# Two-layer trunk: modulated conv and pooling mixer, then top-two expert routing

A Trainium2 kernel in Tile, and a series of changes to it. Each change is traced through the code, then its result is given.

Each of the two layers runs a mixer (gated convolution, pooling and an output product) and then a mixture of 32 experts with two chosen per token. `route` normalises the tokens, ranks the experts, and gathers token columns into `XTp` by one-hot matmuls; between these steps `fill` advances the `ada_gen` generators, whose closing work `flush` runs. `experts` takes 16 pairs of experts through gate, up, down and scatter matmuls and adds the results into `xs`, while `overflow` handles experts with more than `CAP` tokens inside a `tc.If`. PSUM is shared out as 2 + 2 + 1 + 3 one-bank slots in `psA`, `psB`, `psT` and `psD`, and weights stream through 14 ring slots and a few spare tags. Tracked reads and writes order the engines, slots pass from tile to tile when the last access ends, and inside `tc.manual_schedule` the listed engines also keep the order of the code.

## The inputs

The reference program's inputs, by name, type and shape:

~~~text
x: float32 [1, 256, 1024]
c: float32 [1, 1024]
mixer_norm_g: float32 [2, 1024]
w_ada: float32 [2, 1024, 6144]
b_ada: float32 [2, 6144]
w_in: float32 [2, 1024, 3584]
conv_w: float32 [2, 31, 512]
conv_b: float32 [2, 512]
conv_ln_g: float32 [2, 512]
conv_ln_b: float32 [2, 512]
w_conv_out: float32 [2, 512, 1024]
b_conv_out: float32 [2, 1024]
pool_w: float32 [2, 4, 128, 256]
pool_scale: float32 [2, 1024]
w_out: float32 [2, 1024, 1024]
ffn_norm_g: float32 [2, 1024]
w_router_group: float32 [2, 1024, 4]
b_router_group: float32 [2, 4]
w_router_expert: float32 [2, 1024, 32]
b_router_expert: float32 [2, 32]
w_expert_gate: float32 [2, 32, 1024, 256]
w_expert_up: float32 [2, 32, 1024, 256]
w_expert_down: float32 [2, 32, 256, 1024]
final_norm_g: float32 [1024]
~~~

## The kernel

This version passes the check below. Parts that the changes do not touch are left out, as marked.

~~~python
from contextlib import ExitStack
import concourse.bass as bass
import concourse.tile as tile
from concourse import mybir
from concourse._compat import with_exitstack
F32 = mybir.dt.float32
F32R = mybir.dt.float32r
BF = mybir.dt.bfloat16
I32 = mybir.dt.int32
U32 = mybir.dt.uint32
AF = mybir.ActivationFunctionType
OP = mybir.AluOpType
AX = mybir.AxisListType
E = mybir.EngineType
PSUM = bass.MemoryType.PSUM
P = 128
D = 1024
KC = D // P
SEQ = 256
TT = SEQ // P
DEPTH = 2
DCONV = 512
CONV_K = 31
WINDOWS = (2, 4, 8, 16)
NG = 4
EPG = 8
NE = NG * EPG
DE = 256
EPS = 1e-6
CAP = 64
SPC = 256
NCHUNK = SEQ * 2 // SPC
LAST = SEQ * 2 - CAP
RING = 14
SPARE = {"X0": ("mixers", 84), "wh": ("mixers", 84), "hT": ("mixers", 24), "bigA": ("routed", 84), "bigB": ("routed", 84)}
RC = 8 + NE
BIG = 3.0e38
LEAD = 2
START = {0: ((0, 0), 0, 1, 4, 2, 5, 3, 6, 7, (0, 1), (1, 0), (1, 1)),
         1: ((0, 0), (0, 1), 0, 1, 4, 2, 5, 3, 6, 7, (1, 0), (1, 1))}
DIV_DVE = {0, 1, 2, 3}
FILL = (12, 24)
TAPS1, TAPS2 = 7, 6
ON_DVE = {2, 4, 6, 8, 30, 32, 34, 35, 36, 38}
@with_exitstack
def trunk(ctx, tc, x, c, mixer_norm_g, w_ada, b_ada, w_in, conv_w, conv_b, conv_ln_g, conv_ln_b,
# ... lines 47 to 50 left out
    cst = ctx.enter_context(tc.tile_pool(name="cst", bufs=1))
    ring = ctx.enter_context(tc.tile_pool(name="ring", bufs=RING))
    work = ctx.enter_context(tc.tile_pool(name="work", bufs=1))
    two = ctx.enter_context(tc.tile_pool(name="two", bufs=2))
    psA = ctx.enter_context(tc.tile_pool(name="psA", bufs=2, space=PSUM))
    psB = ctx.enter_context(tc.tile_pool(name="psB", bufs=2, space=PSUM))
    psT = ctx.enter_context(tc.tile_pool(name="psT", bufs=1, space=PSUM))
    psD = ctx.enter_context(tc.tile_pool(name="psD", bufs=3, space=PSUM))
    def pa(shape):
        return psA.tile(shape, F32, name="pa", tag="pa")
    def pb(shape):
        return psB.tile(shape, F32, name="pb", tag="pb")
    def pt(shape):
        return psT.tile(shape, F32, name="pt", tag="pt")
    def pd(shape):
        return psD.tile(shape, F32, name="pd", tag="pd")
# ... lines 67 to 72 left out
    state = {"issued": 0, "mixers": -1, "routed": -1}
    def plan(key, src, shape, q=None):
        stream.append((key, src, shape, q))
    def trickle():
# ... lines 77 to 79 left out
    def room(key, q):
        if sum(k not in finished for k in held) < RING:
            held[key] = 1
            return ring.tile([P, 2048], F32, name="wt", tag="wt")
        if q is not None:
            for tag, (when, last) in SPARE.items():
                if state[when] >= key[1] and q < last and spare.get(tag) in (None, *finished):
                    spare[tag] = key
                    return work.tile([P, 2048], F32, name="wx", tag=tag)
    def issue():
        while state["issued"] < len(stream):
            key, src, (a, b), q = stream[state["issued"]]
            t = room(key, q)
            if t is None:
                return
            v = t[:, :a * b].rearrange("p (a b) -> p a b", b=b)
            if isinstance(src, tuple):
                v = v.rearrange("p (i k) h -> p i k h", i=2)
                for i, sr in enumerate(src):
                    nc.sync.dma_start(out=v[:, i], in_=sr)
            else:
                nc.sync.dma_start(out=v, in_=src)
            tiles[key] = v
            state["issued"] += 1
            trickle()
    def need(*keys):
        return [tiles[k] for k in keys]
    def done(key):
        finished.add(key)
        issue()
    def plan_ada(l, m, part=range(4)):
        v = w_ada[l].rearrange("(p k) n -> p k n", k=KC)
        for i in part:
# ... lines 113 to 167 left out
    cT = cst.tile([P, KC], F32, name="cT")
    nc.scalar.dma_start(out=cT, in_=c[0].rearrange("(p k) -> p k", k=KC))
    xs = cst.tile([P, TT, D], F32, name="xs")
    for tt in range(TT):
        nc.scalar.dma_start(out=xs[:, tt, :], in_=x[0, tt * P:(tt + 1) * P, :])
    idc = cst.tile([P, P + 4], F32, name="idc")
    ident = idc[:, 2:P + 2]
    ones = cst.tile([P, P], F32, name="ones")
    tri = cst.tile([P, P], BF, name="tri")
    onesb = cst.tile([P, P], BF, name="onesb")
    Q = cst.tile([P, 2, P], F32, name="Q")
    jmp = work.tile([P, P], I32, name="jmp", tag="xn")
# ... lines 180 to 187 left out
    io64 = cst.tile([P, NE], F32, name="io64")
    ioq = cst.tile([P, NE // 2, 2], F32, name="ioq")
    iob = cst.tile([P, NE // 2], F32, name="iob")
    iog = cst.tile([P, NG, EPG], F32, name="iog")
    io32 = cst.tile([P, NE], F32, name="io32")
    io256 = cst.tile([P, SPC], F32, name="io256")
# ... lines 194 to 200 left out
    mhalf = cst.tile([P, 2], F32, name="mhalf")
    nc.vector.memset(mhalf, -0.5)
    deps = cst.tile([P, 1], F32, name="deps")
    nc.vector.memset(deps, EPS)
    rc16 = cst.tile([P, 4, 16], F32, name="rc16")
    io16 = cst.tile([P, 16], F32, name="io16")
# ... lines 207 to 211 left out
    cact = cst.tile([P, KC], F32, name="cact")
    cb = cst.tile([P, KC, 32], F32, name="cb")
    nc.scalar.activation(cact, cT, AF.Silu)
    nc.vector.tensor_copy(cb, cact[:, :, None].to_broadcast([P, KC, 32]))
    L = [{} for _ in range(DEPTH)]
    def small_ada(l):
        s = L[l]
        s["bcol"] = cst.tile([P, 6, KC], F32, name=f"bcol{l}")
        small.append((s["bcol"], b_ada[l].rearrange("(m p k) -> p m k", p=P, k=KC)))
        for nm, v in (("mg", mixer_norm_g), ("fg", ffn_norm_g)):
            s[nm] = cst.tile([P, KC], F32, name=f"{nm}{l}")
            small.append((s[nm], v[l].rearrange("(p k) -> p k", k=KC)))
        for nm in ("A1", "B1", "A2", "B2"):
            s[nm] = cst.tile([P, KC], F32, name=f"{nm}{l}")
    def small_mix(l):
        s = L[l]
        rt = work.tile([P, 2 * P + D], F32, name="rows", tag="hT")
        rows = rt[:, :2 * P].rearrange("p (a c) -> p a c", c=P)
        nc.gpsimd.memset(rows, 0.0)
        s["brow"] = rt[:, 2 * P:]
        for z in (0, 64):
            small.append((s["brow"][z:z + 1, :], b_ada[l:l + 1, 2 * D:3 * D]))
        small.append((rows[:124, 0, :], conv_w[l].rearrange("k (j c) -> (k j) c", c=P)))
        o = 0
        for v in (conv_b, conv_ln_g, conv_ln_b, b_conv_out, pool_scale):
            n = v.shape[1] // P
            small.append((rows[o:o + n, 1, :], v[l].rearrange("(j c) -> j c", c=P)))
            o += n
        s["wr"] = wr = work.tile([P, KC, RC], F32, name="wr")
        nc.gpsimd.memset(wr, 0.0)
        small.append((wr[:, :, :NG], w_router_group[l].rearrange("(p k) g -> p k g", k=KC)))
        small.append((wr[:, :, EPG:], w_router_expert[l].rearrange("(p k) g -> p k g", k=KC)))
        s["br"] = work.tile([P, RC], F32, name="br")
        nc.gpsimd.memset(s["br"], -BIG)
        small.append((s["br"][:, :NG], b_router_group[l:l + 1, :].to_broadcast([P, NG])))
        small.append((s["br"][:, EPG:], b_router_expert[l:l + 1, :].to_broadcast([P, NE])))
        s["rows"] = rows
    def vec_cols(l):
# ... lines 250 to 253 left out
        col = work.tile([P, 152], F32, name="cols")
# ... lines 255 to 258 left out
        s["bo"], s["ps"] = (col[:, i:i + 8] for i in (136, 144))
    def halves(v, h):
        return v.rearrange("p (m k) -> p m k", k=KC)[:, :, 4 * h:4 * h + 4]
    pending = []
    def flush(keep=None):
        held = []
        while pending:
            m, f = pending.pop(0)
            if m == keep:
                held.append((m, f))
            else:
                f()
        pending.extend(held)
    def ada_gen(l, m):
# ... lines 273 to 275 left out
        for i in range(4):
            w, = need(("ada", l, m, i))
            for a in range(2):
                for h in range(2):
                    j = 64 * h + 32 * a
                    nc.tensor.matmul(ps[j:j + 32, :], cb[:, 2 * i + a, :], halves(w[:, a, :], h),
                                     start=i == 0, stop=i == 3)
                    yield
            done(("ada", l, m, i))
        part = two.tile([P, 512], F32, name="part", bufs=3)
        nc.scalar.copy(part, ps)
        def bias(eng):
            pv = part.rearrange("p (m k) -> p m k", k=4)
            for h in range(2):
                r = slice(64 * h, 64 * h + 1)
                eng.tensor_tensor(pv[r], pv[r], halves(s["brow"][r], h), op=OP.add)
        if m == 2:
            bias(nc.gpsimd)
        def fin():
            if row:
                if m == 5:
                    bias(nc.vector)
                s["g1" if m == 2 else "g2"] = g = work.tile([P, D], F32, name="gb")
                for h in range(2):
                    p = pd([P, 512])
                    nc.tensor.matmul(p, Q[:, h, :], part, start=True, stop=True)
                    nc.scalar.copy(halves(g, h), p)
                return
            p = (pt if m in (0, 3) else pd)([P, 4, P])
            pk = part.rearrange("p (m k) -> p k m", k=4)
            for k in range(4):
                nc.tensor.transpose(p[:, k, :], pk[:, k, :], ident)
# ... lines 308 to 314 left out
        pending.append((m, fin))
    def square(tt, h, dst, ss):
        hs = slice(h * 512, (h + 1) * 512)
        nc.scalar.activation(dst[:, hs], xs[:, tt, hs], AF.Square, scale=float(D) ** -0.5, accum_out=ss[:, h:h + 1])
    def rms_scale(tt, ss):
        sm = two.tile([P, 1], F32, name="sm")
        nc.vector.scalar_tensor_tensor(sm, ss[:, 0:1], ss[:, 1:2], deps, op0=OP.add, op1=OP.add)
        rs = two.tile([P, 1], F32, name="rs", bufs=4)
        nc.gpsimd.tensor_tensor(rs, sm, mhalf[:, :1], op=OP.pow)
        return rs
# ... lines 325 to 328 left out
    def mixer(l, mix, norm, g1):
        s = L[l]
        xn, rss = norm
        hT = [work.tile([P, KC, SEQ], F32R, name="hhl", tag=t) for t in ("bigA", "bigB")]
# ... lines 333 to 341 left out
        def modulate(kp):
            if kp % 2 == 0:
                st["ft"] = (mix, work)[kp // 2].tile([P, 4, SEQ], F32, name="hf", tag=("acc", "t1")[kp // 2])
            f = st["f", kp] = st["ft"][:, 2 * (kp % 2):2 * (kp % 2) + 2, :]
            for kk in range(2):
# ... lines 347 to 350 left out
                else:
                    nc.vector.tensor_scalar(f[:, kk, :], hps[kp][:, kk, :], s["A1"][:, k:k + 1], s["B1"][:, k:k + 1],
                                            op0=OP.mult, op1=OP.add)
        def divide(kp):
            f = st["f", kp]
            ks = slice(2 * kp, 2 * kp + 2)
# ... lines 357 to 359 left out
        vpad = work.tile([P, 4, 30 + SEQ], F32, name="vpad")
        upad = work.tile([P, 4, 16 + SEQ], F32, name="upad", tag="gb")
# ... lines 362 to 365 left out
        bufs = [tuple(work.tile([P, 2, 1024], F32R, name=nm, tag=tag) for nm, tag in pair)
                for pair in ((("whi0", "wh"), ("wlo0", "wl0")), (("whi1", "xn"), ("wlo1", "wl1")))]
        sp = {}
        def do_split(n, hf):
# ... lines 370 to 373 left out
            if n == 19 and hf == 0:
                bufs.append(tuple(work.tile([P, 2, 1024], F32R, name=nm, tag=tag)
# ... lines 376 to 404 left out
        def evac(n):
            if n < 4:
                js = slice(n & 2, (n & 2) + 2)
                if n % 2 == 0:
                    nc.scalar.activation(sg[:, js, :], st["ps"][0], AF.Sigmoid)
                else:
                    nc.vector.tensor_tensor(vpad[:, js, 30:], st["ps"][0], sg[:, js, :], op=OP.mult)
            elif n % 2:
                g = groups[n // 2]
                for bp in range(2):
                    p = st["ps"][bp]
                    if g == 2:
                        nc.scalar.copy(upad[:, 2 * bp:2 * bp + 2, 16:], p)
                    else:
                        o = ((g - 3) % 2) * 4 + 2 * bp
                        nc.scalar.activation(st["ga" if g < 5 else "mixed"][:, o:o + 2, :], p, AF.Sigmoid)
# ... lines 421 to 440 left out
        def pool_sum(i):
            if i == 0:
                st["pw"] = work.tile([P, 7, n16], F32, name="pw", tag="hT")
# ... lines 444 to 447 left out
        def pool_mean(i):
            if i == 0:
                st["pooled"] = work.tile([P, 4, SEQ], F32, name="pooled", tag="t1")
# ... lines 451 to 466 left out
        def total(src):
            t = two.tile([P, 2, SEQ], F32, name="lt", tag="part", bufs=3)
# ... lines 469 to 471 left out
        def ln_a():
# ... lines 473 to 477 left out
            sq = work.tile([P, 4, SEQ], F32, name="sq", tag="vpad")
            nc.scalar.activation(sq, acc, AF.Square)
            st["sq"] = total(sq)
        def ln_b():
# ... lines 482 to 485 left out
            ve = two.tile([P, TT], F32, name="ve")
            nc.vector.tensor_scalar(ve, pv, 1.0 / DCONV, EPS, op0=OP.mult, op1=OP.add)
            rs = two.tile([P, TT], F32, name="rs2")
            nc.gpsimd.tensor_tensor(rs, ve, mhalf, op=OP.pow)
            rb = work.tile([P, TT, P], F32, name="rb", tag="vpad")
# ... lines 491 to 493 left out
        def ln_c():
# ... lines 495 to 498 left out
            ah = work.tile([P, 4, SEQ], F32R, name="ah", tag="vpad")
            al = work.tile([P, 4, SEQ], F32R, name="al", tag="t1")
# ... lines 501 to 507 left out
        with tc.manual_schedule(engines={E.PE, E.DVE, E.Activation, E.Pool}):
# ... lines 509 to 516 left out
            sg = work.tile([P, 4, SEQ], F32, name="sg", tag="t1")
            acc = mix.tile([P, 4, SEQ], F32, name="acc")
            for n in range(14):
                if n == 6:
                    st["mixed"] = work.tile([P, 8, SEQ], F32, name="mixed", tag="X0")
                if n == 11:
                    st["ga"] = work.tile([P, 8, SEQ], F32, name="ga", tag="hT")
# ... lines 524 to 556 left out
            mhl = [work.tile([P, 8, SEQ], F32R, name="mhl", tag=t) for t in ("bigA", "bigB")]
            ah, al = st["ah"], st["al"]
            cps = [(pa if q % 2 == 0 else pb)([P, 2, SEQ]) for q in range(4)]
            mt4 = mix.tile([P, 4, SEQ], F32, name="mt4", tag="acc")
# ... lines 561 to 587 left out
            ps = [[pd([P, 512]), pd([P, 512])], [pd([P, 512]), pt([P, 512])]]
            def out_mm(i, tt, hs=range(2)):
                ts = slice(tt * P, (tt + 1) * P)
                for h in hs:
                    hi, lo = sp[16 + i, h]
                    for mm in range(2):
                        m = 2 * i + mm
                        mm3(ps[tt][h], mhl[0][:, m, ts], mhl[1][:, m, ts], hi[:, mm, :], lo[:, mm, :], m == 0, m == 7)
            def out_add(tt, hs=range(2)):
                for h in hs:
                    hs = slice(h * 512, (h + 1) * 512)
                    t = two.tile([P, 512], F32, name="ot", tag="part", bufs=3)
                    nc.vector.tensor_tensor(t, ps[tt][h], s["g1"][:, hs], op=OP.mult)
                    nc.vector.tensor_tensor(xs[:, tt, hs], xs[:, tt, hs], t, op=OP.add)
# ... lines 602 to 612 left out
    def router_prep(l):
        s = L[l]
        b2 = work.tile([P, KC, RC], F32, name="b2", tag="t1")
        nc.vector.tensor_tensor(b2, s["wr"], s["B2"][:, :, None].to_broadcast([P, KC, RC]), op=OP.mult)
        b2s = two.tile([P, RC], F32, name="b2s", bufs=1)
# ... lines 618 to 620 left out
        s["lb2"] = work.tile([P, RC], F32, name="lb2")
        nc.vector.tensor_tensor(s["lb2"], p, s["br"], op=OP.add)
        nc.vector.tensor_tensor(s["wr"], s["wr"], s["A2"][:, :, None].to_broadcast([P, KC, RC]), op=OP.mult)
    def route(l, moe, out_mm, out_add):
        s = L[l]
        xT = work.tile([P, KC, SEQ], F32, name="xT", tag="wl1")
        xhl = [work.tile([P, TT, D], F32R, name="xhl", tag=t) for t in ("bigA", "bigB")]
        scr = work.tile([P, TT, D], F32, name="scr", tag="xn")
        rtile = work.tile([P, 4 * (30 + SEQ)], F32, name="rtile", tag="vpad")
        rtop = [0]
        def rt(name, shape, dt=F32):
            n = 1
            for d in shape[1:]:
                n *= d
            w = n // 2 if dt == BF else n
            v = rtile[:, rtop[0]:rtop[0] + w]
            rtop[0] += w
            if dt != F32:
                v = v.bitcast(dt)
            return v.rearrange(*{2: ("p a -> p a",), 3: ("p (a b) -> p a b",), 4: ("p (a b c) -> p a b c",)}[len(shape)],
                               **dict(zip("abc"[:len(shape) - 2], shape[1:-1])))
# ... lines 642 to 650 left out
        O = rt("O", [P, TT, 2, NE])
# ... lines 652 to 658 left out
        so = rt("so", [P, NE])
        si = rt("si", [P, NE], I32)
        G2 = work.tile([P, 2, TT, SPC], F32R, name="G2", tag="t1")
        rss = []
        gens = [ada_gen(*a) for a in post[l]]
        def fill(n):
            while n and gens:
                if next(gens[0], 0) == 0:
                    gens.pop(0)
                else:
                    n -= 1
        sss = [two.tile([P, 2], F32, name="ss") for _ in range(TT)]
        tps, rps = {}, {}
        def trans(tt):
            v = xs[:, tt, :].rearrange("p (m k) -> p k m", k=KC)
            tps[tt] = [pa([P, 4, P]), pb([P, 4, P])]
            for h in range(2):
                for kk in range(4):
                    nc.tensor.transpose(tps[tt][h][:, kk, :], v[:, 4 * h + kk, :], ident)
        def evac(tt):
            ts = slice(tt * P, (tt + 1) * P)
            nc.scalar.copy(xT[:, :4, ts], tps[tt][0])
            nc.vector.tensor_copy(xT[:, 4:, ts], tps[tt][1])
        def split(tt, h):
            hs = slice(4 * h, 4 * h + 4)
            x = xs[:, tt, :].rearrange("p (m k) -> p k m", k=KC)[:, hs]
            hi, lo = (t[:, tt, :].rearrange("p (k m) -> p k m", k=KC)[:, hs] for t in xhl)
            return x, hi, lo
        def xn_hi(tt, h):
            x, hi, _ = split(tt, h)
            if tt and h:
                nc.vector.tensor_scalar(hi, x, rss[tt], None, op0=OP.mult)
            else:
                nc.scalar.activation(hi, x, AF.Identity, scale=rss[tt])
        def xn_lo(tt, h):
            x, hi, lo = split(tt, h)
            nc.vector.scalar_tensor_tensor(lo, x, rss[tt], hi.bitcast(F32), op0=OP.mult, op1=OP.subtract)
        def router(tt):
            p = rps[tt] = pa([P, RC])
            for k in range(KC):
                nc.tensor.matmul(p, xT[:, k, tt * P:(tt + 1) * P], s["wr"][:, k, :], start=k == 0, stop=k == KC - 1)
        def topk_a(tt):
            p = rps[tt]
            nc.vector.scalar_tensor_tensor(lg[:, tt, :], p, rss[tt], s["lb2"], op0=OP.mult, op1=OP.add)
            nc.vector.max(out=gm[:, tt, :], in_=lg[:, tt, :EPG])
            nc.vector.max_index(out=gx[:, tt, :], in_max=gm[:, tt, :], in_values=lg[:, tt, :EPG])
            nc.vector.tensor_copy(gi[:, tt:tt + 1], gx[:, tt, 0:1])
            nc.vector.tensor_scalar(pen[:, tt, :], iog.rearrange("p g e -> p (g e)"), gi[:, tt:tt + 1], -BIG,
                                    op0=OP.not_equal, op1=OP.mult)
        def topk_b(tt):
            nc.vector.tensor_tensor(lm[:, tt, :], lg[:, tt, EPG:], pen[:, tt, :], op=OP.add)
            nc.vector.max(out=em[:, tt, :], in_=lm[:, tt, :])
            nc.vector.max_index(out=ex[:, tt, :], in_max=em[:, tt, :], in_values=lm[:, tt, :])
            nc.vector.tensor_copy(ei[:, tt, :], ex[:, tt, 0:2])
            nc.vector.tensor_tensor(O[:, tt], io32[:, None, :].to_broadcast([P, 2, NE]),
                                    ei[:, tt, :, None].to_broadcast([P, 2, NE]), op=OP.is_equal)
            nc.vector.tensor_tensor(O12[:, tt, :], O[:, tt, 0], O[:, tt, 1], op=OP.add)
            nc.vector.tensor_scalar(pen[:, tt, :], io32, ei[:, tt, 0:1], None, op0=OP.is_gt)
            nc.vector.scalar_tensor_tensor(L12[:, tt, :], io32, ei[:, tt, 1:2], pen[:, tt, :], op0=OP.is_gt, op1=OP.add)
        def count():
            p = r["rp"] = pb([P, 4, NE])
            mm = []
            for tt in range(TT):
                mm += [(tt, onesb, L12[:, t2, :]) for t2 in range(TT)]
                mm += [(tt, onesb, O12[:, t2, :]) for t2 in range(tt)]
                mm.append((tt, tri, O12[:, tt, :]))
            mm += [(2, onesb, L12[:, t2, :]) for t2 in range(TT)]
            mm += [(3, onesb, O12[:, t2, :]) for t2 in range(TT)]
            for i, (q, a, b) in enumerate(mm):
                nc.tensor.matmul(p[:, q, :], a, b, start=i == 0, stop=i == len(mm) - 1, skip_group_check=True)
        def pick(dst, src):
            nc.vector.tensor_tensor(po, O, src[:, :, None, :].to_broadcast([P, TT, 2, NE]), op=OP.mult)
            nc.vector.tensor_reduce(out=dst, in_=po, axis=AX.X, op=OP.add)
        def place():
            pick(pk, r["rp"][:, :TT, :])
            for ch in range(NCHUNK):
                if ch:
                    nc.vector.tensor_scalar(pk, pk, float(-SPC), None, op0=OP.add)
                for tt in range(TT):
                    onehot(G2[:, ch], tt, pk[:, tt, :])
        def windows():
            nc.vector.tensor_scalar(so, r["rp"][:, 2, :], float(LAST), None, op0=OP.min)
            nc.vector.tensor_copy(si, so)
            cm = rt("cm", [P, 1])
            nc.vector.tensor_reduce(out=cm, in_=r["rp"][:, 3, :], axis=AX.X, op=OP.max)
            r["fl"] = rt("fl", [P, 1], I32)
            nc.vector.tensor_scalar(r["fl"], cm, float(CAP), None, op0=OP.is_gt)
        def codes():
            lim = pen[:, 0, :]
            nc.vector.tensor_scalar(lim, r["rp"][:, 2, :], float(CAP), None, op0=OP.add)
            nc.vector.tensor_tensor(ov, r["rp"][:, :TT, :], lim[:, None, :].to_broadcast([P, TT, NE]), op=OP.is_ge)
            nc.vector.scalar_tensor_tensor(px, ov, 4096.0, r["rp"][:, :TT, :], op0=OP.mult, op1=OP.add)
            nc.vector.tensor_tensor(px, px, so[:, None, :].to_broadcast([P, TT, NE]), op=OP.subtract)
            for i, t in enumerate((io64, ioq.rearrange("p a b -> p (a b)"))):
                cd = pen
                nc.vector.tensor_tensor(cd, px, t[:, None, :].to_broadcast([P, TT, NE]), op=OP.add)
                pick(code[:, i], cd)
        XTp = [work.tile([P, KC // 2, NCHUNK * SPC], F32, name="XTp", tag=f"wl{h}") for h in range(2)]
        def gather(h):
            for z in range(4):
                kp, ch = 2 * h + z % 2, z // 2
                p = ((pa, pa, pd, pb), (pd, pd, pa, pa))[h][z]([P, 2, SPC])
                for kk in range(2):
                    k = 2 * kp + kk
                    for tt in range(TT):
                        for q in range(2):
                            nc.tensor.matmul(p[:, kk, :], xhl[q][:, tt, k * P:(k + 1) * P], G2[:, ch, tt, :],
                                             start=kk + tt + q == 0, stop=tt + q == 2, skip_group_check=True)
                for kk in range(2):
                    k = 2 * kp + kk
                    dst = XTp[h][:, k % 4, ch * SPC:(ch + 1) * SPC]
                    if kp % 2:
                        nc.scalar.activation(dst, p[:, kk, :], AF.Identity, bias=s["B2"][:, k:k + 1],
                                             scale=s["A2"][:, k:k + 1])
                    else:
                        nc.vector.tensor_scalar(dst, p[:, kk, :], s["A2"][:, k:k + 1], s["B2"][:, k:k + 1],
                                                op0=OP.mult, op1=OP.add)
        r = dict(XTp=XTp, rss=rss, lg=lg, lm=lm, gm=gm, em=em, O=O, ov=ov, po=po, code=code, si=si, rt=rt, fill=fill)
        out_mm(2, 0)
        out_mm(3, 0)
        out_add(0)
        out_mm(2, 1)
        for h in range(2):
            square(0, h, scr[:, 0, :], sss[0])
        trans(0)
        rss.append(rms_scale(0, sss[0]))
        evac(0)
        xn_hi(0, 0)
        xn_hi(0, 1)
        out_mm(3, 1, [0])
        out_add(1, [0])
        router(0)
        topk_a(0)
        square(1, 0, scr[:, 1, :], sss[1])
        out_mm(3, 1, [1])
        state["mixers"] = l
        issue()
        s["brow"] = work.tile([P, D], F32, name="brow", tag="ra")
        for z in (0, 64):
            nc.gpsimd.dma_start(out=s["brow"][z:z + 1, :], in_=b_ada[l:l + 1, 5 * D:6 * D])
        out_add(1, [1])
        xn_lo(0, 0)
        square(1, 1, scr[:, 1, :], sss[1])
        rss.append(rms_scale(1, sss[1]))
        xn_lo(0, 1)
        fill(6)
        trans(1)
        evac(1)
        xn_hi(1, 0)
        xn_hi(1, 1)
        topk_b(0)
        fill(3)
        router(1)
        topk_a(1)
        topk_b(1)
        xn_lo(1, 0)
        fill(FILL[0])
        count()
        place()
        fill(FILL[1])
        xn_lo(1, 1)
        windows()
        gather(0)
        gather(1)
        state["routed"] = l
        issue()
        codes()
        return r
        return r
    def onehot(G, tt, sl):
        nc.vector.tensor_scalar(G[:, tt, :], io256, sl[:, 0:1], None, op0=OP.is_equal)
        nc.vector.scalar_tensor_tensor(G[:, tt, :], io256, sl[:, 1:2], G[:, tt, :].bitcast(F32),
                                       op0=OP.is_equal, op1=OP.add)
    def softmax(l, r):
        rt, O, lg, gm, lm, em = (r[k] for k in ("rt", "O", "lg", "gm", "lm", "em"))
        ge = rt("ge", [P, TT, NG])
        nc.vector.tensor_tensor(ge, lg[:, :, :NG], gm[:, :, 0:1].to_broadcast([P, TT, NG]), op=OP.subtract)
        em2 = rt("em2", [P, TT, NE])
        nc.vector.tensor_tensor(em2, lm, em[:, :, 0:1].to_broadcast([P, TT, NE]), op=OP.subtract)
        pe = rt("pe", [P, TT, 2])
        nc.vector.tensor_tensor(pe, em[:, :, 0:2], em[:, :, 0:1].to_broadcast([P, TT, 2]), op=OP.subtract)
        for t in (ge, em2, pe):
            nc.scalar.activation(t, t, AF.Exp)
        dm = rt("dm", [P, 1])
        nc.scalar.activation(dm, pe[:, 0, 0:1], AF.Silu)
        r.update(ge=ge, em2=em2, pe=pe)
    def weights(l, r, at=None):
        rt, O, ge, em2, pe = (r[k] for k in ("rt", "O", "ge", "em2", "pe"))
        if at is not None:
            top = [0]
            def rt(name, shape):
                n = 1
                for d in shape[1:]:
                    n *= d
                v = at[:, top[0]:top[0] + n]
                top[0] += n
                return v.rearrange("p (a b) -> p a b", b=shape[2]) if len(shape) == 3 else v.rearrange(
                    "p (a b c) -> p a b c", b=shape[2], c=shape[3])
        pg = rt("pg", [P, TT, 1])
        nc.vector.tensor_reduce(out=pg, in_=ge, axis=AX.X, op=OP.add)
        nc.vector.reciprocal(pg, pg)
        es = rt("es", [P, TT, 1])
        nc.vector.tensor_reduce(out=es, in_=em2, axis=AX.X, op=OP.add)
        nc.vector.reciprocal(es, es)
        pn = rt("pn", [P, TT, 2])
        nc.vector.tensor_tensor(pn, pe, es.to_broadcast([P, TT, 2]), op=OP.mult)
        dn = rt("dn", [P, TT, 1])
        nc.vector.tensor_tensor(dn, pn[:, :, 0:1], pn[:, :, 1:2], op=OP.add)
        nc.vector.reciprocal(dn, dn)
        nc.vector.tensor_tensor(pn, pn, pg.to_broadcast([P, TT, 2]), op=OP.mult)
        wt = rt("wt", [P, TT, 2])
        nc.vector.tensor_tensor(wt, pn, dn.to_broadcast([P, TT, 2]), op=OP.mult)
        cw = r["po"]
        nc.vector.tensor_tensor(cw, O, wt[:, :, :, None].to_broadcast([P, TT, 2, NE]), op=OP.mult)
        r["cw"] = cw
        if at is None:
            r["wb"] = wb = rt("wb", [P, TT, 2, NE // 2])
            nc.vector.tensor_tensor(wb, cw[:, :, :, ::2], cw[:, :, :, 1::2], op=OP.add)
    def spread(r):
        code = r["code"]
        rq = two.tile([P, TT, 2, P], F32, name="rq", tag="part", bufs=3)
        dg = two.tile([P, TT, 2, P], F32, name="dg", tag="part", bufs=3)
        for tt in range(TT):
            for i in range(2):
                nc.vector.tensor_scalar(rq[:, tt, i, :], io256[:, :P], code[:, 1, tt, i:i + 1], None, op0=OP.is_equal)
                nc.vector.tensor_scalar(dg[:, tt, i, :], ident, code[:, 0, tt, i:i + 1], None, op0=OP.mult)
        pw = pd([P, NE // 2])
        for n in range(4):
            nc.tensor.matmul(pw, rq[:, n // 2, n % 2, :], r["wb"][:, n // 2, n % 2, :], start=n == 0, stop=n == 3)
        pu = pd([P, TT, 2, P])
        for tt in range(TT):
            nc.tensor.matmul(pu[:, tt], ones, dg[:, tt].rearrange("p a c -> p (a c)"), start=tt == 0, stop=tt == TT - 1,
                             skip_group_check=True)
        r["ws"] = r["rt"]("ws", [P, NE // 2])
        nc.vector.tensor_copy(r["ws"], pw)
        r["ur"] = work.tile([P, 2, TT, P], F32, name="ur")
        nc.scalar.copy(r["ur"], pu.rearrange("p t i c -> p i t c"))
    def overflow(l, r, moe):
        s = L[l]
        eng = [E.PE, E.Activation, E.DVE, E.Pool]
        flag = nc.values_load(r["fl"][0:1, 0:1], engines=eng, min_val=0, max_val=1)
        with (tc.If(flag > 0, label="ov0") if l == 0 else tc.If(flag > 0)):
            xo = work.tile([P, 2, D], F32, name="xo", tag="xn")
            xn = xo[:, 0].rearrange("p (k m) -> p k m", k=KC)
            hT = xo[:, 1].rearrange("p (k t) -> p k t", k=KC)
            wsp = r["XTW"][1].rearrange("p a c -> p (a c)")
            weights(l, r, two.tile([P, 512], F32, name="wsc", tag="part", bufs=3))
            wov = r["lm"]
            nc.vector.tensor_tensor(wov, r["cw"][:, :, 0], r["cw"][:, :, 1], op=OP.add)
            nc.vector.tensor_tensor(wov, r["ov"], wov, op=OP.mult)
            for tt in range(TT):
                nc.scalar.activation(xn, xs[:, tt, :].rearrange("p (m k) -> p k m", k=KC), AF.Identity,
                                     scale=r["rss"][tt])
                for h in range(2):
                    p = pa([P, 4, P])
                    for kk in range(4):
                        nc.tensor.transpose(p[:, kk, :], xn[:, 4 * h + kk, :], ident)
                    for kk in range(4):
                        k = 4 * h + kk
                        nc.vector.tensor_scalar(hT[:, k, :], p[:, kk, :], s["A2"][:, k:k + 1], s["B2"][:, k:k + 1],
                                                op0=OP.mult, op1=OP.add)
                for e in range(NE):
                    p = pa([P, 2, DE])
                    for i, wsrc in enumerate((w_expert_gate, w_expert_up)):
                        wv = wsrc[l, e].rearrange("(p k) h -> p k h", k=KC)
                        for h in range(2):
                            w = wsp.rearrange("p (k h) -> p k h", h=DE)
                            nc.gpsimd.dma_start(out=w, in_=wv[:, 4 * h:4 * h + 4, :])
                            for kk in range(4):
                                k = 4 * h + kk
                                nc.tensor.matmul(p[:, i, :], hT[:, k, :], w[:, kk, :], start=k == 0, stop=k == KC - 1)
                    sl = moe.tile([P, DE], F32, name="sl")
                    nc.scalar.activation(sl, p[:, 0, :], AF.Silu)
                    ac = sl
                    nc.vector.scalar_tensor_tensor(ac, sl, wov[:, tt, e:e + 1], p[:, 1, :], op0=OP.mult, op1=OP.mult)
                    q = pt([P, 2, P])
                    for h in range(2):
                        nc.tensor.transpose(q[:, h, :], ac[:, h * P:(h + 1) * P], ident)
                    aT = moe.tile([P, 2, P], F32, name="aT")
                    nc.vector.tensor_copy(aT, q)
                    o = [pd([P, 512]) for _ in range(2)]
                    for h in range(2):
                        nc.gpsimd.dma_start(out=wsp, in_=w_expert_down[l, e].rearrange("(j p) n -> p j n", p=P)[:, h])
                        for n in range(2):
                            nc.tensor.matmul(o[n], aT[:, h, :], wsp[:, n * 512:(n + 1) * 512], start=h == 0, stop=h == 1)
                    for n in range(2):
                        ns = slice(n * 512, (n + 1) * 512)
                        t = two.tile([P, 512], F32, name="ot", tag="part", bufs=3)
                        nc.vector.tensor_tensor(t, o[n], s["g2"][:, ns], op=OP.mult)
                        nc.vector.tensor_tensor(xs[:, tt, ns], xs[:, tt, ns], t, op=OP.add)
    def experts(l, r, moe):
        s = L[l]
        nb = NE // 2
        GTs, ys = {}, {}
        XTW = r["XTW"] = [work.tile([P, KC, 2 * CAP], F32, name="XTW", tag=t) for t in ("t1", "ra")]
        regs = {}
        def window(b, hs=range(2)):
            if b >= nb:
                return
            for h in hs:
                for j in range(2):
                    e = 2 * b + j
                    if h == hs[0]:
                        regs[e] = nc.values_load(r["si"][0:1, e:e + 1], engines=[E.Activation], min_val=0, max_val=LAST)
                    nc.scalar.copy(XTW[b % 2][:, 4 * h:4 * h + 4, CAP * j:CAP * j + CAP],
                                   r["XTp"][h][:, :, bass.ds(regs[e], CAP)])
        def prep(b):
            if b >= nb:
                return
            g = GTs[b] = moe.tile([P, TT, P], F32R, name="GT", bufs=2)
            u = r["ur"]
            nc.vector.tensor_scalar(g, u[:, 0], iob[:, b:b + 1], None, op0=OP.is_equal)
            nc.vector.scalar_tensor_tensor(g, u[:, 1], iob[:, b:b + 1], g.bitcast(F32), op0=OP.is_equal, op1=OP.add)
        def scatter(b, part):
            if b < 0:
                return
            h, tt = divmod(part, 2)
            hs = slice(h * 512, (h + 1) * 512)
            o = outs[part] = (pa if part < 2 else pd)([P, 512])
            nc.tensor.matmul(o, GTs[b][:, tt, :], ys[b][0][:, hs], start=True, stop=False)
            nc.tensor.matmul(o, GTs[b][:, tt, :], ys[b][1][:, hs], start=False, stop=True)
        def add(b, part):
            if b < 0:
                return
            h, tt = divmod(part, 2)
            hs = slice(h * 512, (h + 1) * 512)
            nc.vector.tensor_tensor(xs[:, tt, hs], xs[:, tt, hs], outs.pop(part), op=OP.add)
        def down(b, n):
            wd = need(*(("ed", l, 2 * b + j) for j in range(2)))
            ns = slice(n * 512, (n + 1) * 512)
            if b < nb - 1:
                wv = [w[:, :, ns] for w in wd]
            else:
                wv = [wd[n][:, j] for j in range(2)]
            o = pd([P, 512])
            for h in range(2):
                for j in range(2):
                    nc.tensor.matmul(o[64 * j:64 * j + 64, :], aTs[b][:, h, 64 * j:64 * j + 64], wv[j][:, h, :],
                                     start=h == 0, stop=h == 1)
            downs[n] = o
        def gain(b, n):
            y = downs["y", n] = two.tile([P, 512], F32, name="y", tag="part", bufs=3)
            nc.vector.tensor_tensor(y, downs.pop(n), s["g2"][:, n * 512:(n + 1) * 512], op=OP.mult)
            nc.scalar.copy(ys[b][0][:, n * 512:(n + 1) * 512], y)
        def rest(b, n):
            yh, yl = (v[:, n * 512:(n + 1) * 512] for v in ys[b])
            nc.vector.tensor_tensor(yl, downs.pop(("y", n)), yh.bitcast(F32), op=OP.subtract)
        outs, downs = {}, {}
        aTs = {}
        def blocks():
          with tc.manual_schedule(engines={E.PE, E.DVE, E.Activation}):
            for b in range(nb):
                p = pb([P, 2, DE])
                XT = XTW[b % 2]
                for h in range(2):
# ... lines 1014 to 1021 left out
                if b == 0:
                    spread(r)
                    prep(0)
                sl = moe.tile([P, DE], F32, name="sl", bufs=1)
                nc.scalar.activation(sl, p[:, 0, :], AF.Silu)
                nc.vector.scalar_tensor_tensor(sl, sl, r["ws"][:, b:b + 1], p[:, 1, :], op0=OP.mult, op1=OP.mult)
                for part in range(3):
                    scatter(b - 1, part)
                add(b - 1, 0)
                q = pt([P, 2, P])
                for h in range(2):
                    nc.tensor.transpose(q[:, h, :], sl[:, h * P:(h + 1) * P], ident)
                aTs[b] = moe.tile([P, 2, P], F32, name="aT", bufs=1)
                nc.vector.tensor_copy(aTs[b], q)
                scatter(b - 1, 3)
                window(b + 1)
                for part in range(1, 4):
                    add(b - 1, part)
                yhl = work.tile([P, 2, D], F32R, name="yhl", tag="xn")
                ys[b] = (yhl[:, 0, :], yhl[:, 1, :])
                if b == nb - 1:
                    break
                for n in range(2):
                    down(b, n)
                gain(b, 0)
                prep(b + 1)
                rest(b, 0)
                gain(b, 1)
                rest(b, 1)
                for j in range(2):
                    done(("ed", l, 2 * b + j))
                if b == 5 and l + 1 < DEPTH:
                    small_mix(l + 1)
                if l + 1 == DEPTH and b in (5, 9):
                    final_gain(b)
          with tc.manual_schedule(engines={E.PE, E.DVE, E.Activation, E.Pool}):
            b = nb - 1
            xn = work.tile([P, TT, D], F32, name="xn", tag="X0")
            sss = [two.tile([P, 2], F32, name="ss") for _ in range(TT)]
# ... lines 1061 to 1081 left out
            for tt in range(TT):
                rss.append(rms_scale(tt, sss[tt]))
            if l + 1 == DEPTH:
                finish(xn, rss)
          return xn, rss
        window(0)
        softmax(l, r)
        r["fill"](100)
        flush()
        overflow(l, r, moe)
        weights(l, r)
        return blocks
    fin_g = {}
    def final_gain(b):
        if b == 5:
            fz = work.tile([P, 2, D], F32, name="fz", tag="hT")
            fin_g["row"], fin_g["b"] = fz[:, 0, :], fz[:, 1, :]
            nc.gpsimd.memset(fin_g["row"], 0.0)
            nc.scalar.dma_start(out=fin_g["row"][0:1, :], in_=final_norm_g.rearrange("(a n) -> a n", a=1))
        else:
            for h in range(2):
                p = pd([P, 512])
                nc.tensor.matmul(p, Q[:, 0, :], fin_g["row"][:, h * 512:(h + 1) * 512], start=True, stop=True)
                nc.scalar.copy(fin_g["b"][:, h * 512:(h + 1) * 512], p)
    def finish(xn, rss):
        h0, h1 = slice(0, 512), slice(512, 1024)
        for tt in range(TT):
            nc.scalar.activation(xn[:, tt, h0], xn[:, tt, h0], AF.Identity, scale=rss[tt])
            nc.vector.scalar_tensor_tensor(xn[:, tt, h1], xs[:, tt, h1], rss[tt], fin_g["b"][:, h1],
                                           op0=OP.mult, op1=OP.mult)
            for hs in (h0, h1):
                nc.sync.dma_start(out=out[0, tt * P:(tt + 1) * P, hs], in_=xn[:, tt, hs])
    tc.mark_branch_hint_location("ov0", hint="LikelyTaken", engines=(E.PE, E.DVE, E.Activation))
    small_ada(0)
    small_mix(0)
    issue()
    xn = work.tile([P, TT, D], F32, name="xn", tag="X0")
    rss = []
    for tt in range(TT):
        ss = two.tile([P, 2], F32, name="ss")
# ... lines 1122 to 1125 left out
    for l in range(DEPTH):
# ... lines 1127 to 1133 left out
        with tc.tile_pool(name=f"mix{l}", bufs=1) as mix:
            outs = mixer(l, mix, norm, g1)
        with tc.tile_pool(name=f"moe{l}", bufs=1) as moe:
# ... lines 1137 to 1140 left out
_INS = ['x', 'c', 'mixer_norm_g', 'w_ada', 'b_ada', 'w_in', 'conv_w', 'conv_b', 'conv_ln_g', 'conv_ln_b',
# ... lines 1142 to 1144 left out
_OUTS = [((1, SEQ, D), 'float32')]
def kernel(**inputs):
# ... lines 1147 to 1151 left out
    for name in _INS:
        a = _np.ascontiguousarray(inputs[name])
        arrays[f"in_{name}_dram"] = a
        args.append(nc.dram_tensor(f"in_{name}_dram", a.shape, mybir.dt.from_np(a.dtype), kind="ExternalInput").ap())
    for i, (shape, dtype) in enumerate(_OUTS):
        dt = mybir.dt.from_np(_np.dtype(dtype))
        args.append(nc.dram_tensor(f"out_{i}_dram", shape, dt, kind="ExternalOutput").ap())
# ... lines 1159 to 1163 left out
~~~

## The check

Each version is built for the chip and then run in the instruction-level simulator with its race detector on. The run must end, and the outputs must be finite and agree with the reference within bounds. A version can fail by a data race (a PSUM bank conflict among them), a semaphore race, a deadlock, NaN or inf, wrong values, a read of memory that it has not written, or a refusal by the build. The simulator fills memory that was never written with NaN and refuses most reads of bytes that still belong to an earlier tile. Tile gives a tile its slot at its first write; tiles of one tag take their slots in the order in which the code first writes them, while other ready work may be reordered; a deadlock over slots is found when the kernel is built.

## Change 1, to the kernel above

~~~diff
--- before.py
+++ after.py
@@ -897,7 +897,7 @@
         s = L[l]
         eng = [E.PE, E.Activation, E.DVE, E.Pool]
         flag = nc.values_load(r["fl"][0:1, 0:1], engines=eng, min_val=0, max_val=1)
-        with (tc.If(flag > 0, label="ov0") if l == 0 else tc.If(flag > 0)):
+        with tc.If(flag > 0):
             xo = work.tile([P, 2, D], F32, name="xo", tag="xn")
             xn = xo[:, 0].rearrange("p (k m) -> p k m", k=KC)
             hT = xo[:, 1].rearrange("p (k t) -> p k t", k=KC)
@@ -974,7 +974,7 @@
                 return
             h, tt = divmod(part, 2)
             hs = slice(h * 512, (h + 1) * 512)
-            o = outs[part] = (pa if part < 2 else pd)([P, 512])
+            o = outs[part] = (pa if b == nb - 2 and part > 1 else pd)([P, 512])
             nc.tensor.matmul(o, GTs[b][:, tt, :], ys[b][0][:, hs], start=True, stop=False)
             nc.tensor.matmul(o, GTs[b][:, tt, :], ys[b][1][:, hs], start=False, stop=True)
         def add(b, part):
@@ -1006,7 +1006,7 @@
         outs, downs = {}, {}
         aTs = {}
         def blocks():
-          with tc.manual_schedule(engines={E.PE, E.DVE, E.Activation}):
+          with tc.manual_schedule(engines={E.PE}):
             for b in range(nb):
                 p = pb([P, 2, DE])
                 XT = XTW[b % 2]
@@ -1111,7 +1111,6 @@
                                            op0=OP.mult, op1=OP.mult)
             for hs in (h0, h1):
                 nc.sync.dma_start(out=out[0, tt * P:(tt + 1) * P, hs], in_=xn[:, tt, hs])
-    tc.mark_branch_hint_location("ov0", hint="LikelyTaken", engines=(E.PE, E.DVE, E.Activation))
     small_ada(0)
     small_mix(0)
     issue()
~~~

The change drops the `ov0` hint, puts all `scatter` outputs in `pd` except parts 2 and 3 of block 14, and leaves only the tensor engine under the manual schedule of the block loop. Two things are to be checked: whether the three `psD` slots come free in the order in which `scatter` and `down` claim them, and whether dependencies alone order the `window`, `add`, `gain` and `rest` work correctly.

On the tensor engine an ordinary trip claims `psD` six times: `scatter(b - 1, ...)` for parts 0 to 3, then `down(b, 0)` and `down(b, 1)`. With three slots, part 3 takes the one that `add(b - 1, 0)` frees, the two downs those of adds 1 and 2, and the next trip's first three scatters those of add 3, `gain(b, 0)` and `gain(b, 1)`. Each freeing read needs only products already issued, so none waits for the claim it serves. Trip 0 has `pw`, `pu` and two downs, and the copies in `spread` empty the first two. In the last layer `final_gain(9)` claims two more, which scalar copies empty. For block 14, parts 2 and 3 use the two `psA` slots; block 15 is scattered in lines left out.

The vector and scalar work is ordered by tracked accesses. `window(b + 1)` rewrites `XTW[(b + 1) % 2]` after the matmuls that read it for block `b - 1`. Each `add` reads and writes its own quarter of `xs`, so successive blocks chain through it. `rest` reads `y` and `yh` after `gain` has written both, and a new `yhl` waits for its single slot until `scatter(b - 1, 3)` has read the old one. Label and hint leave together.

Verdict: it passes the check.

Result: the version passed the check.

## Change 2, to the kernel above

~~~diff
--- before.py
+++ after.py
@@ -897,7 +897,7 @@
         s = L[l]
         eng = [E.PE, E.Activation, E.DVE, E.Pool]
         flag = nc.values_load(r["fl"][0:1, 0:1], engines=eng, min_val=0, max_val=1)
-        with (tc.If(flag > 0, label="ov0") if l == 0 else tc.If(flag > 0)):
+        with tc.If(flag > 0):
             xo = work.tile([P, 2, D], F32, name="xo", tag="xn")
             xn = xo[:, 0].rearrange("p (k m) -> p k m", k=KC)
             hT = xo[:, 1].rearrange("p (k t) -> p k t", k=KC)
@@ -1022,21 +1022,24 @@
                 if b == 0:
                     spread(r)
                     prep(0)
+                window(b + 1)
                 sl = moe.tile([P, DE], F32, name="sl", bufs=1)
                 nc.scalar.activation(sl, p[:, 0, :], AF.Silu)
                 nc.vector.scalar_tensor_tensor(sl, sl, r["ws"][:, b:b + 1], p[:, 1, :], op0=OP.mult, op1=OP.mult)
-                for part in range(3):
-                    scatter(b - 1, part)
-                add(b - 1, 0)
+                scatter(b - 1, 0)
+                scatter(b - 1, 1)
                 q = pt([P, 2, P])
                 for h in range(2):
                     nc.tensor.transpose(q[:, h, :], sl[:, h * P:(h + 1) * P], ident)
                 aTs[b] = moe.tile([P, 2, P], F32, name="aT", bufs=1)
                 nc.vector.tensor_copy(aTs[b], q)
+                add(b - 1, 0)
+                add(b - 1, 1)
+                scatter(b - 1, 2)
                 scatter(b - 1, 3)
-                window(b + 1)
-                for part in range(1, 4):
-                    add(b - 1, part)
+                add(b - 1, 2)
+                add(b - 1, 3)
+                prep(b + 1)
                 yhl = work.tile([P, 2, D], F32R, name="yhl", tag="xn")
                 ys[b] = (yhl[:, 0, :], yhl[:, 1, :])
                 if b == nb - 1:
@@ -1111,7 +1114,6 @@
                                            op0=OP.mult, op1=OP.mult)
             for hs in (h0, h1):
                 nc.sync.dma_start(out=out[0, tt * P:(tt + 1) * P, hs], in_=xn[:, tt, hs])
-    tc.mark_branch_hint_location("ov0", hint="LikelyTaken", engines=(E.PE, E.DVE, E.Activation))
     small_ada(0)
     small_mix(0)
     issue()
~~~

The change drops the `ov0` hint, issues `window(b + 1)` earlier, regroups the `scatter` and `add` calls, and adds a `prep(b + 1)` before `yhl` while the later one stays. Two things are to be checked: whether two `GT` slots suffice for every tile that `prep` makes, and whether `XTW[(b + 1) % 2]` is no longer needed by block `b - 1` when `window(b + 1)` writes it.

`prep(0)` makes one `GT` tile, each trip up to 14 makes two for block `b + 1`, and `prep(16)` returns at `if b >= nb:`. The first of a pair is read only by its own second instruction through `g.bitcast(F32)`, because the later call replaces `GTs[b + 1]`. In trip `b` one slot holds `GTs[b]`, and the other comes free after `scatter(b - 1, 3)`, which stands ahead of both calls. The first tile takes that slot, gives it up, and the second takes it with equal contents. Two slots suffice.

`XT = XTW[b % 2]` makes block `b` read one buffer, while `window(b + 1)` writes the other, last read by the matmuls of block `b - 1`. Those were issued a trip earlier and need nothing that the scalar engine issues later, so the tracked write-after-read wait ends.

The regrouped scatters fit as well. Parts 0 and 1 hold both `psA` slots until their adds. Of the four `psD` claims, part 2 takes the spare slot, part 3 and `down(b, 0)` those of the previous trip's gains, and `down(b, 1)` that of `add(b - 1, 2)`.

Verdict: it passes the check.

Result: the version passed the check.

## Change 3, to the kernel above

~~~diff
--- before.py
+++ after.py
@@ -806,19 +806,19 @@
         evac(1)
         xn_hi(1, 0)
         xn_hi(1, 1)
-        topk_b(0)
+        xn_lo(1, 0)
+        xn_lo(1, 1)
         fill(3)
         router(1)
         topk_a(1)
         topk_b(1)
-        xn_lo(1, 0)
         fill(FILL[0])
         count()
         place()
         fill(FILL[1])
-        xn_lo(1, 1)
         windows()
         gather(0)
+        softmax(l, r)
         gather(1)
         state["routed"] = l
         issue()
~~~

The change issues both `xn_lo(1, ...)` calls earlier, takes out the `topk_b(0)` call there, and adds a `softmax(l, r)` between the gathers beside the one in `experts`. Two things are to be checked: whether `rtile` has room for what both `softmax` calls carve, and whether `O[:, 0]`, `O12[:, 0, :]` and `L12[:, 0, :]` are written before `count` and `place` read them.

A `softmax` carves `ge`, `em2`, `pe` and `dm`: 8 + 64 + 4 + 1 = 77 words. `rtile` has 4 × (30 + 256) = 1144 words per partition. By the shapes in use (most of their `rt` lines are left out), the arrays up to `windows()` take 804; two softmax calls add 154, `weights` 78 and `ws` 16. That makes 1052, so both calls have room.

`topk_b(tt)` is the writer of `O[:, tt]`, `O12[:, tt, :]` and `L12[:, tt, :]`, and of the same halves of `lm` and `em`. After the change only `topk_b(1)` is called, so the halves for `tt` = 0 are not written before `count` and `place`. `count` starts with `L12[:, 0, :]` as an operand, and `pick` in `place` multiplies the whole of `O`.

`rtile` has the tag `vpad` with one slot, and the tile before it there was `ah`, 4 × 256 = 1024 words. The unwritten halves lie below word 804, so their bytes still belong to `ah`, and the read is refused. The new `softmax` would read `lm[:, 0, :]` too, but `count` comes first in the code. A chip would route 128 tokens by leftover data.

Verdict: it reads memory that it has not written, or goes out of bounds.

Result: the version read memory that it had not written, or went out of bounds.

~~~text
RuntimeError: Attempt to read data for sbuf tensor rtile_1684 (id: 148) accessed memory that's potentially conflicting with
  - ah_1369 (line 499, id: 120)
~~~

## Change 4, on top of change 2

~~~diff
--- before.py
+++ after.py
@@ -284,17 +284,13 @@
             done(("ada", l, m, i))
         part = two.tile([P, 512], F32, name="part", bufs=3)
         nc.scalar.copy(part, ps)
-        def bias(eng):
+        if row:
             pv = part.rearrange("p (m k) -> p m k", k=4)
             for h in range(2):
                 r = slice(64 * h, 64 * h + 1)
-                eng.tensor_tensor(pv[r], pv[r], halves(s["brow"][r], h), op=OP.add)
-        if m == 2:
-            bias(nc.gpsimd)
+                nc.gpsimd.tensor_tensor(pv[r], pv[r], halves(s["brow"][r], h), op=OP.add)
         def fin():
             if row:
-                if m == 5:
-                    bias(nc.vector)
                 s["g1" if m == 2 else "g2"] = g = work.tile([P, D], F32, name="gb")
                 for h in range(2):
                     p = pd([P, 512])
@@ -679,20 +675,15 @@
             ts = slice(tt * P, (tt + 1) * P)
             nc.scalar.copy(xT[:, :4, ts], tps[tt][0])
             nc.vector.tensor_copy(xT[:, 4:, ts], tps[tt][1])
-        def split(tt, h):
-            hs = slice(4 * h, 4 * h + 4)
-            x = xs[:, tt, :].rearrange("p (m k) -> p k m", k=KC)[:, hs]
-            hi, lo = (t[:, tt, :].rearrange("p (k m) -> p k m", k=KC)[:, hs] for t in xhl)
-            return x, hi, lo
-        def xn_hi(tt, h):
-            x, hi, _ = split(tt, h)
-            if tt and h:
-                nc.vector.tensor_scalar(hi, x, rss[tt], None, op0=OP.mult)
+        def xn_hi(tt, a):
+            if a:
+                nc.scalar.copy(xhl[0][:, tt, :], scr[:, tt, :])
             else:
-                nc.scalar.activation(hi, x, AF.Identity, scale=rss[tt])
+                nc.scalar.activation(scr[:, tt, :].rearrange("p (k m) -> p k m", k=KC),
+                                     xs[:, tt, :].rearrange("p (m k) -> p k m", k=KC), AF.Identity, scale=rss[tt])
         def xn_lo(tt, h):
-            x, hi, lo = split(tt, h)
-            nc.vector.scalar_tensor_tensor(lo, x, rss[tt], hi.bitcast(F32), op0=OP.mult, op1=OP.subtract)
+            hs = slice(h * 512, (h + 1) * 512)
+            nc.gpsimd.tensor_tensor(xhl[1][:, tt, hs], scr[:, tt, hs], xhl[0][:, tt, hs].bitcast(F32), op=OP.subtract)
         def router(tt):
             p = rps[tt] = pa([P, RC])
             for k in range(KC):
@@ -842,38 +833,26 @@
         dm = rt("dm", [P, 1])
         nc.scalar.activation(dm, pe[:, 0, 0:1], AF.Silu)
         r.update(ge=ge, em2=em2, pe=pe)
-    def weights(l, r, at=None):
+    def weights(l, r):
         rt, O, ge, em2, pe = (r[k] for k in ("rt", "O", "ge", "em2", "pe"))
-        if at is not None:
-            top = [0]
-            def rt(name, shape):
-                n = 1
-                for d in shape[1:]:
-                    n *= d
-                v = at[:, top[0]:top[0] + n]
-                top[0] += n
-                return v.rearrange("p (a b) -> p a b", b=shape[2]) if len(shape) == 3 else v.rearrange(
-                    "p (a b c) -> p a b c", b=shape[2], c=shape[3])
         pg = rt("pg", [P, TT, 1])
         nc.vector.tensor_reduce(out=pg, in_=ge, axis=AX.X, op=OP.add)
         nc.vector.reciprocal(pg, pg)
         es = rt("es", [P, TT, 1])
         nc.vector.tensor_reduce(out=es, in_=em2, axis=AX.X, op=OP.add)
         nc.vector.reciprocal(es, es)
-        pn = rt("pn", [P, TT, 2])
-        nc.vector.tensor_tensor(pn, pe, es.to_broadcast([P, TT, 2]), op=OP.mult)
+        nc.vector.tensor_tensor(pe, pe, es.to_broadcast([P, TT, 2]), op=OP.mult)
         dn = rt("dn", [P, TT, 1])
-        nc.vector.tensor_tensor(dn, pn[:, :, 0:1], pn[:, :, 1:2], op=OP.add)
+        nc.vector.tensor_tensor(dn, pe[:, :, 0:1], pe[:, :, 1:2], op=OP.add)
         nc.vector.reciprocal(dn, dn)
-        nc.vector.tensor_tensor(pn, pn, pg.to_broadcast([P, TT, 2]), op=OP.mult)
+        nc.vector.tensor_tensor(pe, pe, pg.to_broadcast([P, TT, 2]), op=OP.mult)
         wt = rt("wt", [P, TT, 2])
-        nc.vector.tensor_tensor(wt, pn, dn.to_broadcast([P, TT, 2]), op=OP.mult)
+        nc.vector.tensor_tensor(wt, pe, dn.to_broadcast([P, TT, 2]), op=OP.mult)
         cw = r["po"]
         nc.vector.tensor_tensor(cw, O, wt[:, :, :, None].to_broadcast([P, TT, 2, NE]), op=OP.mult)
+        r["wb"] = wb = rt("wb", [P, TT, 2, NE // 2])
+        nc.vector.tensor_tensor(wb, cw[:, :, :, ::2], cw[:, :, :, 1::2], op=OP.add)
         r["cw"] = cw
-        if at is None:
-            r["wb"] = wb = rt("wb", [P, TT, 2, NE // 2])
-            nc.vector.tensor_tensor(wb, cw[:, :, :, ::2], cw[:, :, :, 1::2], op=OP.add)
     def spread(r):
         code = r["code"]
         rq = two.tile([P, TT, 2, P], F32, name="rq", tag="part", bufs=3)
@@ -902,7 +881,6 @@
             xn = xo[:, 0].rearrange("p (k m) -> p k m", k=KC)
             hT = xo[:, 1].rearrange("p (k t) -> p k t", k=KC)
             wsp = r["XTW"][1].rearrange("p a c -> p (a c)")
-            weights(l, r, two.tile([P, 512], F32, name="wsc", tag="part", bufs=3))
             wov = r["lm"]
             nc.vector.tensor_tensor(wov, r["cw"][:, :, 0], r["cw"][:, :, 1], op=OP.add)
             nc.vector.tensor_tensor(wov, r["ov"], wov, op=OP.mult)
@@ -974,7 +952,7 @@
                 return
             h, tt = divmod(part, 2)
             hs = slice(h * 512, (h + 1) * 512)
-            o = outs[part] = (pa if part < 2 else pd)([P, 512])
+            o = outs[part] = (pa if b == nb - 2 and part > 1 else pd)([P, 512])
             nc.tensor.matmul(o, GTs[b][:, tt, :], ys[b][0][:, hs], start=True, stop=False)
             nc.tensor.matmul(o, GTs[b][:, tt, :], ys[b][1][:, hs], start=False, stop=True)
         def add(b, part):
@@ -1006,7 +984,7 @@
         outs, downs = {}, {}
         aTs = {}
         def blocks():
-          with tc.manual_schedule(engines={E.PE, E.DVE, E.Activation}):
+          with tc.manual_schedule(engines={E.PE}):
             for b in range(nb):
                 p = pb([P, 2, DE])
                 XT = XTW[b % 2]
@@ -1046,11 +1024,8 @@
                     break
                 for n in range(2):
                     down(b, n)
-                gain(b, 0)
-                prep(b + 1)
-                rest(b, 0)
-                gain(b, 1)
-                rest(b, 1)
+                    gain(b, n)
+                    rest(b, n)
                 for j in range(2):
                     done(("ed", l, 2 * b + j))
                 if b == 5 and l + 1 < DEPTH:
@@ -1089,10 +1064,10 @@
           return xn, rss
         window(0)
         softmax(l, r)
+        weights(l, r)
         r["fill"](100)
         flush()
         overflow(l, r, moe)
-        weights(l, r)
         return blocks
     fin_g = {}
     def final_gain(b):
~~~

The change computes `weights` once before `overflow`, builds `xhl` through `scr`, moves the `bias` adds to Pool, and alters the `scatter` pools, the `prep` calls and the block schedule. Two things are to be checked: whether `r["cw"]`, held in `po`, keeps its values until `overflow` reads it, and whether `psD` slots free in the order in which `scatter` and `down` claim them.

`weights` puts `cw` in `r["po"]`. The other writer of `po` is `pick`, called from `place` and `codes` inside `route`, which returns `r` before `experts` can use it. Between `weights` and `overflow` stand only `r["fill"](100)` and `flush()`, which write no part of `rtile`. `overflow` then forms `wov` in `lm`, whose reader `em2` was computed in `softmax`. Scaling `pe` in place is safe because `weights` now runs once per layer, after `dm` has read it.

Per trip the tensor engine claims `psD` for parts 0 to 3 and the two downs. Part 3 and the downs take the slots freed by adds 0, 1 and 2; the next three parts take those of add 3 and the two gains. None of these reads waits for a later matmul. Parts 2 and 3 of block 14 go to `psA`, which has two slots.

`xhl` also holds: `xn_hi(tt, 0)` fills `scr[:, tt, :]` after both squares, `xn_hi(tt, 1)` rounds it, and `xn_lo` subtracts on Pool, all in SBUF. For `m == 5`, `s["brow"]` is loaded ahead of `fill(6)`, so the Pool bias finds it.

Verdict: it passes the check.

Result: the version passed the check.

## Change 5, on top of change 4

~~~diff
--- before.py
+++ after.py
@@ -741,14 +741,13 @@
             nc.vector.scalar_tensor_tensor(px, ov, 4096.0, r["rp"][:, :TT, :], op0=OP.mult, op1=OP.add)
             nc.vector.tensor_tensor(px, px, so[:, None, :].to_broadcast([P, TT, NE]), op=OP.subtract)
             for i, t in enumerate((io64, ioq.rearrange("p a b -> p (a b)"))):
-                cd = pen
+                cd = pen if i else lm
                 nc.vector.tensor_tensor(cd, px, t[:, None, :].to_broadcast([P, TT, NE]), op=OP.add)
                 pick(code[:, i], cd)
         XTp = [work.tile([P, KC // 2, NCHUNK * SPC], F32, name="XTp", tag=f"wl{h}") for h in range(2)]
-        def gather(h):
-            for z in range(4):
-                kp, ch = 2 * h + z % 2, z // 2
-                p = ((pa, pa, pd, pb), (pd, pd, pa, pa))[h][z]([P, 2, SPC])
+        def gather(ch):
+            for kp in range(KC // 2):
+                p = ((pa, pa, pd, pd), (pb, pd, pa, pa))[ch][kp]([P, 2, SPC])
                 for kk in range(2):
                     k = 2 * kp + kk
                     for tt in range(TT):
@@ -757,7 +756,7 @@
                                              start=kk + tt + q == 0, stop=tt + q == 2, skip_group_check=True)
                 for kk in range(2):
                     k = 2 * kp + kk
-                    dst = XTp[h][:, k % 4, ch * SPC:(ch + 1) * SPC]
+                    dst = XTp[k // 4][:, k % 4, ch * SPC:(ch + 1) * SPC]
                     if kp % 2:
                         nc.scalar.activation(dst, p[:, kk, :], AF.Identity, bias=s["B2"][:, k:k + 1],
                                              scale=s["A2"][:, k:k + 1])
@@ -775,7 +774,6 @@
         rss.append(rms_scale(0, sss[0]))
         evac(0)
         xn_hi(0, 0)
-        xn_hi(0, 1)
         out_mm(3, 1, [0])
         out_add(1, [0])
         router(0)
@@ -788,6 +786,8 @@
         for z in (0, 64):
             nc.gpsimd.dma_start(out=s["brow"][z:z + 1, :], in_=b_ada[l:l + 1, 5 * D:6 * D])
         out_add(1, [1])
+        topk_b(0)
+        xn_hi(0, 1)
         xn_lo(0, 0)
         square(1, 1, scr[:, 1, :], sss[1])
         rss.append(rms_scale(1, sss[1]))
@@ -797,7 +797,8 @@
         evac(1)
         xn_hi(1, 0)
         xn_hi(1, 1)
-        topk_b(0)
+        xn_lo(1, 0)
+        xn_lo(1, 1)
         fill(3)
         router(1)
         topk_a(1)
@@ -807,9 +808,9 @@
         count()
         place()
         fill(FILL[1])
-        xn_lo(1, 1)
         windows()
         gather(0)
+        softmax(l, r)
         gather(1)
         state["routed"] = l
         issue()
@@ -929,17 +930,15 @@
         nb = NE // 2
         GTs, ys = {}, {}
         XTW = r["XTW"] = [work.tile([P, KC, 2 * CAP], F32, name="XTW", tag=t) for t in ("t1", "ra")]
-        regs = {}
-        def window(b, hs=range(2)):
+        def window(b):
             if b >= nb:
                 return
-            for h in hs:
-                for j in range(2):
-                    e = 2 * b + j
-                    if h == hs[0]:
-                        regs[e] = nc.values_load(r["si"][0:1, e:e + 1], engines=[E.Activation], min_val=0, max_val=LAST)
+            for j in range(2):
+                e = 2 * b + j
+                v = nc.values_load(r["si"][0:1, e:e + 1], engines=[E.Activation], min_val=0, max_val=LAST)
+                for h in range(2):
                     nc.scalar.copy(XTW[b % 2][:, 4 * h:4 * h + 4, CAP * j:CAP * j + CAP],
-                                   r["XTp"][h][:, :, bass.ds(regs[e], CAP)])
+                                   r["XTp"][h][:, :, bass.ds(v, CAP)])
         def prep(b):
             if b >= nb:
                 return
@@ -1063,7 +1062,6 @@
                 finish(xn, rss)
           return xn, rss
         window(0)
-        softmax(l, r)
         weights(l, r)
         r["fill"](100)
         flush()
~~~

The change makes `gather` run by chunk, moves `softmax` between the gathers, uses `lm` as scratch in `codes`, reorders the `topk_b`, `xn_hi` and `xn_lo` calls, and simplifies `window`. Two things are to be checked: whether `softmax` has finished with `lm` before `codes` overwrites it, and whether each `gather` tile gets its PSUM slot while `r["rp"]` still holds one of `psB`.

`softmax` reads `lm` in the subtraction that writes `em2`, a carve of its own. `codes`, called after `gather(1)`, writes `lm` through `cd` on the same vector engine, and the tracked write-after-read edge keeps it behind. Both `topk_b` calls precede `softmax`, so both halves of `lm` are written. No line needs the logits afterwards: `weights` uses `em2`, and `overflow` uses `lm` as the destination `wov`.

`r["rp"]` holds one of two `psB` slots from `count` until `px` is formed in `codes`. The `trans` tiles of `psB` were emptied by `evac`, so the single `pb` of `gather(1)` has the other slot. `gather(0)` claims two `pa`, free since `topk_a(1)` read `rps[1]`, and two `pd`, which fit even with a third `psD` slot under an open `ada_gen` accumulation. The `pd` and two `pa` of `gather(1)` take over slots as the first chunk's copies to `XTp` end, and those copies need no later matmul.

The loops write all 2 × 8 pieces of `XTp`, and `window` reads both halves with one loaded offset `v`. Each `xn_hi` pair still precedes its `xn_lo` calls.

Verdict: it passes the check.

Result: the version passed the check.
